# A change to a kernel

A Trainium2 kernel in raw Bass. Each change is traced through the code before it is run; then its result is given, and at the end why.

## The inputs

From the reference program:

~~~python
D_MODEL = 1024
BATCH = 1
SEQ = 512
DEPTH = 1
CHUNK = 64
Q_BLOCK = 128
PLE_DIM = 256
D_MIX = D_MODEL
D_ATTN = D_MIX // 2
D_CONV = D_MIX - D_ATTN
N_HEADS_A = 4
HEAD_DIM_V = D_ATTN // N_HEADS_A
HEAD_DIM_QK = HEAD_DIM_V // 2
CONV_WIDTH = 3
N_IN_PARTS = 8
D_IN = 4 * D_ATTN + 4 * D_CONV
EPS = 1e-6
SUBLN_EPS = 1e-5
DEPTH_2 = 2
N_MIXERS = 2
FOURIER_GROUPS = 4
FOURIER_GROUP_DIM = D_MODEL // FOURIER_GROUPS
RET_HEADS = 4
RET_QK_DIM = D_MODEL // RET_HEADS
RET_V_DIM = 2 * RET_QK_DIM
RET_CHUNK = 128
ROPE_BASE = 10000.0
D_FF = -(-8 * D_MODEL // (3 * 256)) * 256
_drawn_inputs = setup_inputs
def setup_inputs(seed=0):
    out = dict(first_inputs(seed))
    for name, value in second_inputs(seed + 1).items():
        if name != "x":
            out[name + "_2"] = value
    return out
def setup_inputs(seed=0):
    import zlib
    import numpy as np
    out = dict(_drawn_inputs(seed))
    spreads = {}
    factors = {'lambda_k1': 4.164,
     'lambda_q2': 4.39,
     'subln_gain': 6.354,
     'post_norm_gain': 4.275,
     'ple_norm_gain': 7.597,
     'b_ada_2': 5.312,
     'norm_mix_g_2': 44.333,
     'norm_ffn_g_2': 8.0,
     'final_norm_g_2': 8.049,
     'b_ada_final_2': 4.289}
    for name, (base, spread) in spreads.items():
        noise = np.random.default_rng([zlib.crc32(name.encode()), seed]).standard_normal(out[name].shape)
        drawn = base * np.exp(spread * noise) if base else spread * noise
        out[name] = __import__('jax').numpy.asarray(drawn.astype(out[name].dtype))
    for name, factor in factors.items():
        out[name] = (out[name] * factor).astype(out[name].dtype)
    return out
~~~

## The kernel

This version passes the check below. Parts that the changes do not touch are left out, as marked.

~~~python
import concourse.bass as bass
from concourse import mybir
from contextlib import ExitStack
P = 128
S = 512
D = 1024
KD = D // P
NH = 4
FF = 2816
FT = FF // P
NF = S // 2 + 2
HALF = (12, FT - 12)
TB = S // P
RING = 4
# ... lines 15 to 20 left out
SPLIT = {4: (6, 7), 5: (7,), 6: (4, 5, 6, 7), 7: (7,)}
# ... lines 22 to 33 left out
def gemm_order(K, M, ks=None, first_outer=True):
    ks = list(ks or range(K))
    out = []
    m0 = 0
    if first_outer:
        m0 = 4
        out += [(k, m) for k in ks[:-2] for m in range(4)]
        out += [(k, m) for m in range(4) for k in ks[-2:]]
    return out + [(k, m) for m in range(m0, M) for k in ks]
ATT_KS = (0, 1, 2, 4, 5, 6, 7, 3)
CH = {}
# ... lines 45 to 52 left out
TI = {}
# ... lines 54 to 60 left out
BANK, TURN = [], []
# ... lines 62 to 65 left out
    BANK[_t] = (0, 1, 2, 5, 6, 3, 4)[(_t - TI["out"]) % 7]
# ... lines 67 to 71 left out
    BANK[_t] = (_t - TI["ret"]) % 7
# ... lines 73 to 75 left out
AUX = {}
# ... lines 77 to 80 left out
    AUX[_name] = _c
# ... lines 82 to 95 left out
def build(nc, W, ADA, XT, PT, COLS, DIST, ROPE, DECAY, OUT):
    fp32, f32r = mybir.dt.float32, mybir.dt.float32r
    ALU, ACT, AX = mybir.AluOpType, mybir.ActivationFunctionType, mybir.AxisListType
    ctx = ExitStack()
    with ctx:
        def sb(name, shape, dt=fp32):
            return ctx.enter_context(nc.sbuf_tensor(name, shape, dt))
        def sem(name):
            return ctx.enter_context(nc.semaphore(name))
# ... lines 105 to 109 left out
        X = sb("X", [P, KD, S])
        a_hi = sb("a_hi", [P, KD, S], f32r)
        a_lo = sb("a_lo", [P, KD, S], f32r)
        b_hi = sb("b_hi", [P, 12, S], f32r)
        b_lo = sb("b_lo", [P, 12, S], f32r)
        sq = sb("sq", [P, 2, S])
        sqsum = sb("sqsum", [P, S])
        rinv = sb("rinv", [P, S])
        tmp = sb("tmp", [P, 2, S])
# ... lines 119 to 124 left out
        rcol = sb("rcol", [P, TB])
# ... lines 126 to 128 left out
        banks = ctx.enter_context(nc.psum_tensor("banks", [P, 8, 512], fp32))
        aux = banks[:, 7, :]
# ... lines 131 to 133 left out
        zero, eps6, eps5, neglam, gsub = (small[:, n:n + 1] for n in range(5))
# ... lines 135 to 146 left out
        Q, K, VB, ZA, dist, bias = (area(n) for n in range(6))
# ... lines 148 to 150 left out
        G = scr[:, 13 * S:14 * S + 2]
        lamt = scr[:, 15 * S:15 * S + 256]
        MIX, E = area(0, 8), area(8, 8)
# ... lines 154 to 159 stand in the diff
        HD = area(4, 2)
        FM = area(0, 4)
        FU = area(4, 4)
# ... lines 163 to 167 left out
        raw_in = [sem(f"raw_in{s}") for s in range(RING)]
        whi = sem("whi")
        wlo = sem("wlo")
        w_used = sem("w_used")
        ada_in = [sem(f"ada_in{s}") for s in range(ADA_RING)]
        ada_sum = sem("ada_sum")
        x_in = [sem(f"x_in{m}") for m in range(KD)]
        first_in, first_hi, rest_in = sem("first_in"), sem("first_hi"), sem("rest_in")
        cols_in, p_in, dist_in, rope_in, dec_in = (
            sem(n) for n in ("cols_in", "p_in", "dist_in", "rope_in", "dec_in"))
        const = sem("const")
        link_s = sem("dve_link")
        tile_ready, raw_ready, z_ready = sem("tile_ready"), sem("raw_ready"), sem("z_ready")
        pre_sum = sem("pre_sum")
        bank_read = [sem(f"bank_read{b}") for b in range(7)]
        aux_ready, aux_free = sem("aux_ready"), sem("aux_free")
        sq_ready, sq_added, r_ready = sem("sq_ready"), sem("sq_added"), sem("r_ready")
        res_done = sem("res_done")
        h_ready, h_hi, a_ready = sem("h_ready"), sem("h_hi"), sem("a_ready")
        lam_in, lam_e = sem("lam_in"), sem("lam_e")
        za_t, sc_ready, sc_read, nm_ready, ex_ready, w_ready = (
            sem(n) for n in ("za_t", "sc_ready", "sc_read", "nm_ready", "ex_ready", "w_ready"))
        v_hi, wt_hi, pv_ready, o_copied, o_sq, o_r, o_out, mix_hi, mix_ready = (
# ... lines 191 to 198 stand in the diff
            sem(n) for n in ("gt_s", "xh", "xl", "shift_hi", "shift_ready"))
        z_hi, f_low, f_sum, f_hi, f_ready = (sem(n) for n in ("z_hi", "f_low", "f_sum", "f_hi", "f_ready"))
        half_ready, half_read, half_sq, half_sum, half_stats, half_ln, half_r = (
            sem(n) for n in ("half_ready", "half_read", "half_sq", "half_sum", "half_stats", "half_ln", "half_r"))
        half_h, half_hi, half_a, half_scaled, half_done, fin = (
            sem(n) for n in ("half_h", "half_hi", "half_a", "half_scaled", "half_done", "fin"))
        hid_t, hid_hi, hid_ready = (sem(n) for n in ("hid_t", "hid_hi", "hid_ready"))
        x_scaled, x_done = sem("x_scaled"), sem("x_done")
        rot, rot_hi, rot_ready, v_mean, vv_hi, v_ready, gg_t, pd, pd_hi, y_sq, y_qs, y_r, y_f, y_hi, y_ready = (
            sem(n) for n in ("rot", "rot_hi", "rot_ready", "v_mean", "vv_hi", "v_ready", "gg_t", "pd", "pd_hi",
                             "y_sq", "y_qs", "y_r", "y_f", "y_hi", "y_ready"))
        out_done = sem("out_done")
# ... lines 211 to 217 left out
            return slice(7 * P, 8 * P) if s == 3 else slice(S * s, S * s + S - P * s)
        NORMS = dict(pre=0, post=1, ple=2, four=3, ffn0=4, rnorm=5, ffn1=6, final=7)
# ... lines 220 to 226 stand in the diff
            n = SPLIT[v].index(m)
            return banks[:, BANK[front_tile[v] + n] if v in front_tile else 6, FRONT]
        def back_of(t):
            return banks[:, BANK[t], BACK]
# ... lines 231 to 236 left out
        def read_out(ins, t):
            ins.then_inc(bank_read[BANK[t]], 1)
        def wait_read(eng, at, t):
            eng.wait_ge(bank_read[BANK[t]], at("bank", TURN[t] + 1))
        flat = At()
        @block.sync
        def _(sp):
            def load_w(at, c, first=False):
                if not first:
                    sp.wait_ge(wlo, at.pieces(c - RING + 1))
# ... lines 247 to 277 left out
            sp.dma_start(w_raw[:, 0, HT * 2:], W[0][:, HT * 2:]).then_inc(raw_in[0], 16)
# ... lines 279 to 282 left out
            sp.dma_start(cols[:, other_cols], COLS[:, other_cols]).then_inc(rest_in, 16)
# ... lines 284 to 295 left out
            until(CH["up1a"] + 10)
            turns(2 * KD // 4, 4, 1)
# ... lines 298 to 307 stand in the diff
                pool.wait_ge(whi, at("chunk", c + 1))
                for q in range(QUARTERS):
                    part = slice(q * QW, (q + 1) * QW)
                    pool.tensor_tensor(w_lo[:, c % RING, part], w_raw[:, c % RING, part],
                                       w_hi[:, c % RING, part].bitcast(fp32), ALU.subtract).then_inc(wlo, 1)
            for c in range(2):
                for q in range(QUARTERS):
# ... lines 315 to 317 left out
                    pool.tensor_tensor(w_lo[:, c, part], w_raw[:, c, part], w_hi[:, c, part].bitcast(fp32),
                                       ALU.subtract).then_inc(wlo, 1)
# ... lines 320 to 329 left out
        def _(act):
            act.dma_start(cols[:, early_cols], COLS[:, early_cols]).then_inc(cols_in, 16)
            def split_w(at, c, first=False, free=False):
                if c >= N_CHUNK:
                    return
                act.wait_ge(raw_in[c % RING], at("slot", 16 * (c // RING + 1)))
                if not first and not free:
                    act.wait_ge(w_used, at("chunk", c - RING + 1))
                act.activation(w_hi[:, c % RING, :], w_raw[:, c % RING, :], ACT.Copy).then_inc(whi, 1)
# ... lines 339 to 343 left out
            def rsqrt(u, n, eps, done, at=flat):
# ... lines 345 to 348 left out
                act.activation(rinv[:, :], rinv[:, :], ACT.Exp, scale=-0.5).then_inc(done, 1)
            def vector(g):
                return lambda m: mod[:, KD * g + m:KD * g + m + 1]
            def split_squares(v):
                for n, m in enumerate(SPLIT[v]):
                    act.wait_ge(half_read, SPLIT_AT[v] + n + 1)
                    act.activation(front_of(v, m), X[:, m, FRONT], ACT.Square).then_inc(half_sq, 1)
            def back_square(v, t0, m):
                residual_made(act, v, m)
                dst = sq[:, 1, BACK] if v == 7 else back_of(t0 + m)
                act.activation(dst, X[:, m, BACK], ACT.Square).then_inc(sq_ready, 1)
            def front_rsqrt(v):
                act.wait_ge(half_stats, v - 3)
                act.activation(rinv[:, FRONT], aux[:, FRONT], ACT.Ln, bias=eps6, scale=1.0 / D).then_inc(half_ln, 1)
                act.wait_ge(half_ln, v - 3)
                act.activation(rinv[:, FRONT], rinv[:, FRONT], ACT.Exp, scale=-0.5).then_inc(half_r, 1)
            def back_rsqrt(u):
                act.wait_ge(aux_ready, u + 1)
                act.activation(rinv[:, BACK], aux[:, BACK], ACT.Ln, bias=eps6, scale=1.0 / D).then_inc(aux_free, 1)
                act.wait_ge(aux_free, u + 1)
# ... lines 369 to 375 stand in the diff
                    hi(m, FRONT)
                split_squares(v)
# ... lines 378 to 409 left out
            for m in range(KD):
                act.wait_ge(x_in[m], 16)
                act.activation(a_hi[:, m, :], X[:, m, :], ACT.Identity, bias=zero,
                               scale=col("pre", m)).then_inc(h_hi, 1)
# ... lines 414 to 436 left out
            t0, c0 = TI["body"], CH["body"]
# ... lines 438 to 443 left out
            def weights_hi(at, b):
# ... lines 445 to 447 left out
                ins = act.activation(query_block(b_hi, b), src, ACT.Copy)
                if b == 3:
                    ins = act.activation(key_rows(b_hi)[:, key_row(3)], aux[:, 3 * P:S], ACT.Copy)
                ins.then_inc(wt_hi, 1)
            with act.Fori(0, NH) as i:
# ... lines 453 to 458 left out
                act.activation(tmp[:, 1, :], banks[:, 3, :], ACT.Tanh, scale=0.5).then_inc(za_t, 1)
                exps(at, 1)
                act.wait_ge(aux_ready, at("aux", AUX["body"] + 1))
                act.activation(b_hi[:, 8, :], aux, ACT.Copy).then_inc(v_hi, 1)
# ... lines 463 to 468 left out
                split_w(at, c0 + 10)
                weights_hi(at, 2)
                weights_hi(at, 3)
                act.wait_ge(z_ready, at("two", 2))
                act.activation(tmp[:, 1, :], banks[:, 3, :], ACT.Tanh, scale=0.5).then_inc(zc_t, 1)
# ... lines 474 to 481 stand in the diff
                split_w(at, c0 + 11)
                rsqrt(AUX["body"] + 5, P, eps5, o_r, at)
                act.wait_ge(o_out, at("one", 1))
                act.activation(b_hi[:, bass.ds(i, 1), :].rearrange("p a s -> p (a s)"), tmp[:, 0, :],
                               ACT.Copy).then_inc(mix_hi, 1)
            act.dma_start(PV, PT).then_inc(p_in, 16)
            act.wait_ge(p_in, 16)
            act.activation(b_hi[:, 8:10, :].rearrange("p k s -> p (k s)"), PV, ACT.Copy).then_inc(p_hi, 1)
            c0, t0 = CH["out"], TI["out"]
            for n in range(8):
                if n != 3:
                    split_w(flat, c0 + n + 4)
                if n >= 3:
                    for m in ((0, 1, 2, 3) if n == 3 else (n,)):
                        wait_tile(act, flat, t0 + m)
# ... lines 497 to 505 stand in the diff
                read_out(act.activation(E[:, m, :], banks[:, BANK[t], :], ACT.Copy), t)
            def x_high(m):
# ... lines 508 to 514 stand in the diff
            e_tile(3)
            for m in range(KD):
                x_high(m)
                if m < 4:
                    e_tile(m + 4)
                if m == 1:
                    split_w(flat, CH["ple"] + 4)
                if m == 4:
                    split_w(flat, CH["ple"] + 5)
# ... lines 524 to 529 stand in the diff
                        residual_made(act, v, m)
                    else:
                        wait_read(act, flat, t0)
                    dst = banks[:, BANK[t0 + m], :] if m else sqsum[:, :]
                    act.activation(dst, X[:, m, :], ACT.Square).then_inc(sq_ready, 1)
            def gate_tile(m):
                wait_tile(act, flat, t0 + m)
                bank = banks[:, BANK[t0 + m], :]
                act.activation(bank, bank, ACT.Tanh, scale=0.5).then_inc(gt_s, 1)
            def gate_post(m):
                act.wait_ge(x_new, KD + m + 1)
                dst = banks[:, BANK[t0 + m], :] if m else sqsum[:, :]
                act.activation(dst, X[:, m, :], ACT.Square).then_inc(sq_ready, 1)
                ins = act.activation(XH[:, m, :], X[:, m, :], ACT.Identity, bias=zero,
                                     scale=gs[:, KD + m:KD + m + 1])
                if m:
                    ins.then_inc(xh, 1)
                else:
                    read_out(ins, t0)
            for n in range(8):
# ... lines 550 to 556 stand in the diff
                if n == 3:
                    for m in range(4):
                        gate_tile(m)
                        if m == 0:
                            split_w(flat, c0 + n + 4)
# ... lines 562 to 569 left out
            act.wait_ge(aux_ready, AUX["four"] + 1)
            act.activation(rcol[:, :], aux[:, 0:TB], ACT.Ln, bias=eps6, scale=1.0 / D).then_inc(aux_free, 1)
            act.wait_ge(aux_free, AUX["four"] + 1)
            act.activation(rcol[:, :], rcol[:, :], ACT.Exp, scale=-0.5).then_inc(r_ready, 1)
            act.wait_ge(r_ready, NORMS["four"] + 1)
            c0, t1 = CH["dft1"], TI["dft1"]
            for z in range(2 * NH):
# ... lines 577 to 585 stand in the diff
            c0, t0 = CH["dft2"], TI["dft2"]
            for g in range(NH):
                if g == 2:
                    split_w(flat, c0 + 5)
                if g == 3:
                    split_w(flat, c0 + 6)
# ... lines 592 to 597 left out
                for n in range(2):
                    act.wait_ge(f_sum, 2 * g + n + 1)
                    act.activation(b_hi[:, 2 * g + n, :], FM[:, 2 * (g % 2) + n, :], ACT.Copy).then_inc(f_hi, 1)
            split_w(flat, c0 + 7)
            c0, t0 = CH["fout"], TI["fout"]
# ... lines 603 to 641 left out
            def down_last(K, m):
                order = gemm_order(K, KD)
# ... lines 644 to 657 left out
            def head(at, c, t):
                for n in range(3):
                    split_w(at, c + n + 4)
                for n in range(5):
# ... lines 662 to 667 left out
                    if n:
                        act.wait_ge(v_mean, at("four", n))
                        act.activation(b_hi[:, 3 + n, :], VR[:, (n - 1) % 2, :], ACT.Identity,
                                       bias=vmean[:, n - 1:n]).then_inc(vv_hi, 1)
# ... lines 672 to 693 left out
                def y_high(n):
                    act.wait_ge(y_f, at("four", n + 1))
                    act.activation(b_hi[:, 8 + n, :], Y[:, n, :], ACT.Copy, scale=0.5).then_inc(y_hi, 1)
# ... lines 697 to 707 left out
            c0, t0 = CH["retbody"], TI["retbody"]
            with act.Fori(0, NH - 1) as i:
                at = Head(i, **RB)
                act.dma_start(DEC, DECAY[bass.ds(i + 1, 1), :, :].rearrange("a p n -> (a p) n")).then_inc(dec_in, 16)
                keys_queries(at, c0, t0)
                for n in range(4):
# ... lines 714 to 726 stand in the diff
            front_rsqrt(7)
            def finish(m, scaled, part, done):
                act.wait_ge(scaled, m + 1)
                act.activation(X[:, m, part], X[:, m, part], ACT.Identity, bias=vector(12)(m)).then_inc(done, 1)
            for m in range(2):
                finish(m, half_scaled, FRONT, half_done)
            back_square(7, t0, KD - 1)
            for m in range(2, 4):
                finish(m, half_scaled, FRONT, half_done)
            back_rsqrt(AUX["final"])
            for m in range(4, KD):
                finish(m, half_scaled, FRONT, half_done)
# ... lines 739 to 745 stand in the diff
            def link(ins, at=flat):
                linked[0] += 1
                ins.then_inc(link_s, 1)
                dve.wait_ge(link_s, at("link", linked[0]))
            steps = [0]
            def ada(at=flat, k=1):
                for _ in range(k):
# ... lines 753 to 757 left out
                    if f == 0:
                        ins = dve.tensor_scalar(ada_acc[:, :], src, cact[:, 0:1], None, ALU.mult)
                    else:
                        dve.wait_ge(ada_sum, at("ada", a))
                        ins = dve.scalar_tensor_tensor(out=ada_acc[:, :], in0=src, scalar=cact[:, f:f + 1],
                                                       in1=ada_acc[:, :], op0=ALU.mult, op1=ALU.add)
                    ins.then_inc(ada_sum, 1)
            def ada_out(u, g, at=flat, bank=None):
# ... lines 766 to 771 left out
                if bank is None:
                    dve.tensor_tensor(dst, aux[:, 0:KD], b, ALU.add).then_inc(aux_free, 1)
                    return
                if bank == 6:
                    turned = banks[:, 6:8, :].rearrange("p a (f q) -> p (a f) q", q=P)
                    link(dve.tensor_reduce(ada_col, turned, AX.X, ALU.add), at)
                else:
                    for n, half in enumerate((bank, 7)):
                        turned = banks[:, half, :].rearrange("p (f q) -> p f q", q=P)
                        ins = dve.tensor_reduce(ada_col[:, 4 * n:4 * n + 4], turned, AX.X, ALU.add)
# ... lines 782 to 788 stand in the diff
                    dve.wait_ge(sq_added, added(v) + m - 1)
                dve.tensor_tensor(sqsum[:, :], sqsum[:, :], sq[:, m % 2, :], ALU.add).then_inc(sq_added, 1)
            def front_tile_made(v, m, g):
                dve.wait_ge(half_ready, SPLIT_AT[v] + SPLIT[v].index(m) + 1)
                dve.scalar_tensor_tensor(out=X[:, m, FRONT], in0=front_of(v, m),
                                         scalar=mod[:, KD * g + m:KD * g + m + 1], in1=X[:, m, FRONT],
# ... lines 795 to 800 left out
            def add_full(v, t0, m):
                dve.wait_ge(sq_ready, 8 * v + m + 1)
                wait_read(dve, flat, t0 + m - 1)
                read_out(dve.tensor_tensor(sqsum[:, :], sqsum[:, :], banks[:, BANK[t0 + m], :], ALU.add), t0 + m)
            def add_front(v, t0, m):
# ... lines 806 to 811 left out
                dve.tensor_tensor(sqsum[:, FRONT], sqsum[:, FRONT], front_of(v, m), ALU.add).then_inc(half_sum, 1)
            def add_back(v, t0, m):
                dve.wait_ge(sq_ready, 8 * v + m + 1)
# ... lines 815 to 823 stand in the diff
                low, full = [half_h, half_hi, half_a], [h_ready, h_hi, a_ready]
                def mult(m, part):
                    base = KH * (a - 1) if part is FRONT else 8 * a
# ... lines 827 to 839 stand in the diff
                    back_tile_made(v, t0, 4, g)
                    add_back(v, t0, 4)
# ... lines 842 to 884 left out
            def residual(at, t, m, g, kept=False):
                wait_tile(dve, at, t)
                ins = dve.scalar_tensor_tensor(out=X[:, m, :], in0=banks[:, BANK[t], :],
# ... lines 888 to 932 left out
            link(dve.tensor_scalar(gple, col("ple", 0, KD), 0.5, None, ALU.mult))
# ... lines 934 to 941 left out
            A0 = AUX["body"]
# ... lines 943 to 962 left out
            def weights_lo(at, b):
                n = (b + 1) * P
                dve.wait_ge(wt_hi, at("unit", b + 1))
                src = aux[:, 0:min(n, 3 * P)].rearrange("p (s q) -> p s q", q=P)
                ins = dve.tensor_tensor(query_block(b_lo, b), src, query_block(b_hi, b).bitcast(fp32), ALU.subtract)
                if b == 3:
                    last = key_row(3)
                    ins = dve.tensor_tensor(key_rows(b_lo)[:, last], aux[:, 3 * P:S],
                                            key_rows(b_hi)[:, last].bitcast(fp32), ALU.subtract)
                ins.then_inc(aux_free, 1)
# ... lines 973 to 981 left out
            with dve.Fori(0, NH) as i:
# ... lines 983 to 1014 left out
                link(dve.tensor_scalar(tmp[:, 0, :], G[:, 0:S], tap[0], None, ALU.mult), at)
                for j in (1, 2):
                    link(dve.scalar_tensor_tensor(out=tmp[:, 0, :], in0=G[:, j:j + S], scalar=tap[j],
                                                  in1=tmp[:, 0, :], op0=ALU.mult, op1=ALU.add), at)
                    if j == 1:
# ... lines 1020 to 1027 stand in the diff
                read_out(dve.scalar_tensor_tensor(out=sq[:, 1, :], in0=tmp[:, 1, :], scalar=1.0, in1=banks[:, 3, :],
# ... lines 1029 to 1036 stand in the diff
                dve.scalar_tensor_tensor(out=b_lo[:, bass.ds(i + 4, 1), :].rearrange("p a s -> p (a s)"),
                                         in0=tmp[:, 0, :], scalar=0.5,
                                         in1=b_hi[:, bass.ds(i + 4, 1), :].rearrange("p a s -> p (a s)").bitcast(fp32),
                                         op0=ALU.mult, op1=ALU.subtract).then_inc(mix_ready, 1)
                ada(at, 2)
                dve.wait_ge(o_r, at("one", 1))
                dve.wait_ge(o_copied, at("one", 1))
# ... lines 1044 to 1048 left out
                dve.wait_ge(o_out, at("one", 1))
                dve.tensor_tensor(b_lo[:, bass.ds(i, 1), :].rearrange("p a s -> p (a s)"), tmp[:, 0, :],
                                  b_hi[:, bass.ds(i, 1), :].rearrange("p a s -> p (a s)").bitcast(fp32),
                                  ALU.subtract).then_inc(mix_ready, 1)
# ... lines 1053 to 1058 left out
            dve.tensor_tensor(b_lo[:, 8:10, :].rearrange("p k s -> p (k s)"), PV,
                              b_hi[:, 8:10, :].rearrange("p k s -> p (k s)").bitcast(fp32),
                              ALU.subtract).then_inc(p_ready, 1)
            t0 = TI["out"]
            for n in range(8):
                if n >= 3:
                    for m in ((0, 1, 2, 3) if n == 3 else (n,)):
                        dve.wait_ge(sq_ready, 8 + m + 1)
                        read_out(dve.tensor_copy(MIX[:, m, :], banks[:, BANK[t0 + m], :]), t0 + m)
# ... lines 1068 to 1078 stand in the diff
                                  ALU.subtract).then_inc(xg_ready, 1)
            dve.wait_ge(r_ready, 2)
            for m in range(KD):
                wait_read(dve, flat, t0 + m)
                link(dve.tensor_tensor(tmp[:, m % 2, :], MIX[:, m, :], rinv[:, :], ALU.mult))
                dve.scalar_tensor_tensor(out=X[:, m, :], in0=tmp[:, m % 2, :], scalar=col("post", m), in1=X[:, m, :],
                                         op0=ALU.mult, op1=ALU.add).then_inc(x_new, 1)
                if m:
                    xg_lo(m - 1)
                if m == 2:
                    ada_out(AUX["ada4"], 4)
# ... lines 1090 to 1096 stand in the diff
            scale_columns(1, col("mix", 0, KD), 1)
            for m in range(4, KD):
                wait_read(dve, flat, t1 + m)
# ... lines 1100 to 1103 left out
            dve.scalar_tensor_tensor(out=shift_hl[:, :, 1], in0=mod[:, 0:KD], scalar=float(S),
                                     in1=shift_hl[:, :, 0].bitcast(fp32), op0=ALU.mult,
                                     op1=ALU.subtract).then_inc(shift_ready, 1)
            def xg_low(m):
# ... lines 1108 to 1111 left out
                dve.scalar_tensor_tensor(out=XL[:, m, :], in0=X[:, m, :], scalar=gs[:, KD + m:KD + m + 1],
                                         in1=XH[:, m, :].bitcast(fp32), op0=ALU.mult,
                                         op1=ALU.subtract).then_inc(xl, 1)
# ... lines 1115 to 1119 left out
            for m in range(KD):
# ... lines 1121 to 1124 left out
                dve.tensor_tensor(X[:, m, :], X[:, m, :], bank, ALU.add).then_inc(x_new, 1)
# ... lines 1126 to 1128 left out
                    xg_low(m - 1)
            add_gate_square(KD - 1)
            xg_low(KD - 1)
# ... lines 1132 to 1139 stand in the diff
                                                   op0=ALU.mult, op1=ALU.subtract)
                read_out(ins, td + z)
            dve.wait_ge(aux_ready, AUX["fshift"] + 1)
            parts = aux[:, 0:8 * NH].rearrange("p (g n) -> p g n", n=8)
            link(dve.tensor_reduce(corr[:, 0:NH], parts[:, :, 0:2], AX.X, ALU.add))
            link(dve.tensor_copy(corr[:, NH:2 * NH], corr[:, 0:NH]))
            dve.tensor_reduce(corr[0:1, NH:2 * NH], parts[0:1, :, 2:4], AX.X, ALU.add).then_inc(aux_free, 1)
            dve.wait_ge(aux_free, AUX["fshift"] + 1)
            ada(k=2)
            t0 = TI["dft2"]
            def fourier_lo(g):
                for n in range(2):
                    dve.wait_ge(f_hi, 2 * g + n + 1)
                    dve.tensor_tensor(b_lo[:, 2 * g + n, :], FM[:, 2 * (g % 2) + n, :],
                                      b_hi[:, 2 * g + n, :].bitcast(fp32), ALU.subtract).then_inc(f_ready, 1)
# ... lines 1155 to 1399 left out
        def _(pe):
            pos = [0, 0]
            def chunk_begins(at, width, fine=False, waits=True):
                c, q = pos
                slot = c % RING
# ... lines 1405 to 1505 left out
            def gemm(at, t0, M, ks, rhs, ready=None, first_outer=True, hook=None, norm=None, begun=0, split=None,
                     signal=tile_ready):
                seen, opened = set(), set()
                order = gemm_order(len(ks), M, ks, first_outer)
                n_of = {}
                if begun:
                    order = order[4 * begun:]
                    opened = set(range(4))
                    n_of = {m: begun for m in range(4)}
                if split:
                    order = [(k, m) for k, m in order if m not in SPLIT[split]]
# ... lines 1517 to 1551 left out
            def rhs_a(k):
                return a_hi[:, k, :], a_lo[:, k, :]
            def rhs_b(k):
                return b_hi[:, k, :], b_lo[:, k, :]
            def stats(at, u):
# ... lines 1557 to 1569 stand in the diff
                for f in range(KD):
                    mm = pe.matmul(aux[:, f:f + 1], ada_acc[:, f * P:(f + 1) * P], ones[:, 0:1], start=True, stop=True)
                mm.then_inc(aux_ready, 1)
            def ada_turn(at, u, g, bank):
                pe.wait_ge(ada_sum, at("ada", KD * (g + 1)))
                pe.wait_ge(aux_free, at("aux", u))
# ... lines 1576 to 1582 left out
            A0, t0 = AUX["body"], TI["body"]
# ... lines 1584 to 1628 left out
                transpose_w(at, 2)
                body_head(at, 7, lambda n: transpose_w(at, 3) if n == 6 else None)
            def body_tail(at, n):
# ... lines 1632 to 1645 stand in the diff
                    scores(flat, 0)
            gemm(flat, t0, 4, range(KD), rhs_a, lambda k: pe.wait_ge(a_ready, k + 1), hook=first_hook, norm=0,
                 signal=raw_ready)
# ... lines 1649 to 1667 left out
            def out_hook(n):
                body_tail(last, n)
                if n == 31:
                    pe.wait_ge(aux_free, AUX["body"] + 7 * NH)
            gemm(flat, TI["out"], KD, ATT_KS, rhs_b, mix_wait, hook=out_hook)
            pe.wait_ge(p_ready, 1)
            def gemm_e(t0):
                for m in range(KD):
                    wait_bank(flat, t0 + m)
# ... lines 1677 to 1683 stand in the diff
            def gate_wait(k):
# ... lines 1685 to 1691 stand in the diff
            def rinv_columns():
                wait_read(pe, flat, TI["gate"] + KD - 1)
                pe.wait_ge(aux_free, AUX["four"])
                for tt in range(TB):
                    mm = pe.matmul(aux[:, tt:tt + 1], sqsum[:, tt * P:(tt + 1) * P], ones[:, 0:1], start=True, stop=True)
                mm.then_inc(aux_ready, 1)
            def shift_columns():
                pe.wait_ge(shift_ready, 1)
                pe.wait_ge(aux_free, AUX["fshift"])
# ... lines 1701 to 1732 left out
            td, t1 = t0, TI["dft2"]
            c0 = CH["dft2"]
            begun = set()
            def table(g, tt, cos):
                c, half = c0 + 2 * cos + tt // 2, tt % 2
# ... lines 1738 to 1816 left out
            def token_major(at, t0):
                for k in range(KD):
                    for tt in range(TB):
# ... lines 1820 to 1828 left out
                        pe.matmul(out, a_lo[:, k, c], wh, start=False, stop=False)
                        mm = pe.matmul(out, a_hi[:, k, c], wh, start=False, stop=(k == KD - 1))
                        if k == KD - 1:
# ... lines 1832 to 1839 stand in the diff
                gemm(at, t, 1, range(KD), rhs_a, None, False)
                ts = t + 1
                for s in range(TB):
# ... lines 1843 to 1928 left out
def tables():
# ... lines 1930 to 1932 left out
    scale = (S * 256) ** -0.5
# ... lines 1934 to 1980 left out
    build(nc, OUT=out, **aps)
    r = run(nc, [{f"in_{k}": v for k, v in data.items()}], core_ids=[0])
    return r.results[0]["out"].transpose(2, 1, 0).reshape(1, S, D)
~~~

## The check

Each version is built for the chip and then run in the instruction-level simulator with its race detector on. The run must end, and the outputs must be finite and agree with the reference within bounds. A version can fail by a data race, a semaphore race, a deadlock, NaN or inf, wrong values, a read of memory that it has not written, or a refusal by the build. The simulator fills memory that was never written with NaN and refuses most reads of bytes that still belong to an earlier tile. The race detector takes semaphore waits and drains, with what follows from them, as order. Queue order serves between TensorE's matmuls and transposes, except in the row-tile case below; on another engine it does not order a compute instruction's write after an earlier compute instruction's read, whatever the distance. It also counts as data races, when nothing orders them, two engines on one PSUM bank and 32-partition quadrant, reads included; two matmuls from different row tiles of one tiling mode into one bank and quadrant; and two Pool instructions in which different Q7 cores both read or both write the same 16 partitions, the cores being counted from each operand's start partition. A wait on an engine's compute instruction covers its earlier compute instructions. Most reads of SBUF or PSUM bytes last written under another tensor's name are refused, padding included.

## Change 1, to the kernel above

~~~diff
--- before.py
+++ after.py
@@ -154,6 +154,8 @@
         PV = scr[:, 16 * S:18 * S]
         XH, XL = b_hi, b_lo
         RPRE, RPRE2 = area(16), area(17)
+        def normed_of(m, part):
+            return tmp[:, m % 2, part] if part is FRONT else banks[:, 4 + m % 2, part]
         KQ = ada_raw[:, :, :].rearrange("p a (b s) -> p (a b) s", s=S)
         T2 = area(0, 2)
         SG = area(2, 2)
@@ -191,8 +193,7 @@
             sem(n) for n in ("v_hi", "wt_hi", "pv_ready", "o_copied", "o_sq", "o_r", "o_out", "mix_hi",
                              "mix_ready"))
         zc_t, cv_out = sem("zc_t"), sem("cv_out")
-        o_sum, o_rest, y_sum, y_rest = (sem(n) for n in ("o_sum", "o_rest", "y_sum", "y_rest"))
-        sum_hi, sum_lo = sem("sum_hi"), sem("sum_lo")
+        y_sum, y_rest, sum_hi, sum_lo = (sem(n) for n in ("y_sum", "y_rest", "sum_hi", "sum_lo"))
         p_hi, p_ready = sem("p_hi"), sem("p_ready")
         x_new, xg_hi, xg_ready, e_ready = (sem(n) for n in ("x_new", "xg_hi", "xg_ready", "e_ready"))
         gt_s, xh, xl, shift_hi, shift_ready = (
@@ -220,7 +221,7 @@
         def col(name, n=0, k=1):
             return cols[:, COL[name] + n:COL[name] + n + k]
         def added(v):
-            return (0, 6, 13, 20, 20, 26, 32, 38)[v]
+            return (0, 6, 13)[v]
         FRONT, BACK = slice(0, HT), slice(HT, S)
         front_tile = {4: TI["fout"] + 1, 6: TI["retout"]}
         def front_of(v, m):
@@ -298,10 +299,11 @@
             until(N_CHUNK)
             assert pos == [N_CHUNK, N_ADA * KD], pos
             for done, count, part, first, last in ((half_done, 4, FRONT, 0, 4), (half_done, 8, FRONT, 4, 8),
-                                                   (x_done, 2, BACK, 0, 2), (x_done, 4, BACK, 2, 4), (fin, 2, BACK, 6, 8)):
+                                                   (x_done, 2, BACK, 0, 2), (x_done, 4, BACK, 2, 4),
+                                                   (x_done, 5, BACK, 4, 5), (fin, 1, BACK, 6, 7)):
                 sp.wait_ge(done, count)
                 sp.dma_start(OUT[:, first:last, part], X[:, first:last, part]).then_inc(out_done, 16)
-            sp.wait_ge(out_done, 6 * 16)
+            sp.wait_ge(out_done, 8 * 16)
         @block.gpsimd
         def _(pool):
             def lo_part(at, c, first=False):
@@ -369,7 +371,7 @@
                 act.activation(rinv[:, BACK], rinv[:, BACK], ACT.Exp, scale=-0.5).then_inc(r_ready, 1)
             def split_norm(v, a, u, t0, shift, c):
                 def hi(m, part):
-                    act.activation(a_hi[:, m, part], tmp[:, m % 2, part], ACT.Identity,
+                    act.activation(a_hi[:, m, part], normed_of(m, part), ACT.Identity,
                                    bias=shift(m)).then_inc(half_hi if part is FRONT else h_hi, 1)
                 def front(m):
                     act.wait_ge(half_h, KH * (a - 1) + m + 1)
@@ -474,8 +476,6 @@
                 act.wait_ge(pv_ready, at("one", 1))
                 act.activation(sq[:, 0, :], banks[:, 4, :], ACT.Copy).then_inc(o_copied, 1)
                 act.activation(sqsum[:, :], banks[:, 4, :], ACT.Square).then_inc(o_sq, 1)
-                act.wait_ge(o_sq, at("one", 1))
-                act.activation(b_hi[:, 8, :], sqsum[:, :], ACT.Copy).then_inc(o_sum, 1)
                 act.wait_ge(cv_out, at("one", 1))
                 act.activation(b_hi[:, bass.ds(i + 4, 1), :].rearrange("p a s -> p (a s)"), tmp[:, 0, :], ACT.Copy,
                                scale=0.5).then_inc(mix_hi, 1)
@@ -497,9 +497,6 @@
                         square(flat, 1, m, banks[:, BANK[t0 + m], :])
                         if n == 3 and m == 0:
                             split_w(flat, c0 + n + 4)
-            def sum_high(n, v):
-                act.wait_ge(sq_added, added(v) + 7)
-                act.activation(b_hi[:, 10, :], sqsum[:, :], ACT.Copy).then_inc(sum_hi, 1)
             def e_tile(m):
                 t = TI["ple"] + m
                 wait_tile(act, flat, t)
@@ -508,7 +505,6 @@
                 act.wait_ge(x_new, m + 1)
                 act.activation(a_hi[:, m, :], X[:, m, :], ACT.Copy).then_inc(xg_hi, 1)
             e_tile(0)
-            sum_high(0, 1)
             e_tile(1)
             rsqrt(AUX["post"], D, eps6, r_ready)
             e_tile(2)
@@ -524,6 +520,9 @@
             for m in range(KD):
                 square(flat, 2, m, E[:, m, :])
             c0, t0 = CH["gate"], TI["gate"]
+            def sum_high():
+                act.wait_ge(sq_added, added(2) + 7)
+                act.activation(b_hi[:, 10, :], sqsum[:, :], ACT.Copy).then_inc(sum_hi, 1)
             def residual_squares(v, t0, ms):
                 for m in ms:
                     if m:
@@ -550,7 +549,7 @@
                 if n not in (3, 7):
                     split_w(flat, c0 + n + 4)
                 if n == 0:
-                    sum_high(1, 2)
+                    sum_high()
                 if n == 1:
                     act.activation(shift_hl[:, :, 0], mod[:, 0:KD], ACT.Copy, scale=float(S)).then_inc(shift_hi, 1)
                     rsqrt(AUX["ple"], D, eps6, r_ready)
@@ -577,9 +576,8 @@
                 wait_tile(act, flat, t1 + z)
                 for h in range(2):
                     half, tt = slice(2 * P * h, 2 * P * (h + 1)), 2 * (z % 2) + h
-                    ins = act.activation(a_hi[:, z, half], banks[:, BANK[t1 + z], half], ACT.Identity, bias=zero,
-                                         scale=rcol[:, tt:tt + 1])
-                ins.then_inc(z_hi, 1)
+                    act.activation(a_hi[:, z, half], banks[:, BANK[t1 + z], half], ACT.Identity, bias=zero,
+                                   scale=rcol[:, tt:tt + 1]).then_inc(z_hi, 1)
                 if z == 3:
                     act.wait_ge(aux_ready, AUX["fshift"] + 1)
                     split_w(flat, c0 + 4, free=True)
@@ -714,13 +712,10 @@
                     split_w(at, c0 + 4 + n + 4)
                 head(at, c0 + 8, t0 + 12)
             c0, t0 = CH["retout"], TI["retout"]
-            order = gemm_order(4, KD)
             act.preload_act_table_set("natural_log_exp_and_others")
-            for n in range(4):
-                if n < 2:
-                    split_w(flat, c0 + n + 4)
-                residual_squares(6, t0, [m for m in range(KD) if m not in SPLIT[6]
-                                         and max(q for q, (k, mm) in enumerate(order) if mm == m) // 8 == n])
+            split_w(flat, c0 + 4)
+            residual_squares(6, t0, [m for m in range(KD) if m not in SPLIT[6]])
+            split_w(flat, c0 + 5)
             swiglu(1, 7, t0)
             t0 = TI["down1b"]
             split_squares(7)
@@ -739,7 +734,9 @@
             for m in range(KD - 2):
                 finish(m, x_scaled, BACK, x_done)
             act.wait_ge(x_done, KD - 2)
-            act.dma_start(OUT[:, 4:6, BACK], X[:, 4:6, BACK]).then_inc(out_done, 16)
+            act.dma_start(OUT[:, 5, BACK], X[:, 5, BACK]).then_inc(out_done, 16)
+            act.wait_ge(fin, 2)
+            act.dma_start(OUT[:, 7, BACK], X[:, 7, BACK]).then_inc(out_done, 16)
         @block.vector
         def _(dve):
             linked = [0]
@@ -782,7 +779,7 @@
                     link(ins, at)
                 dve.tensor_tensor(dst, ada_col, b, ALU.add).then_inc(aux_free, 1)
             def add_square(v, m):
-                if m in (-1, 0) or (v, m) == (0, KD - 1):
+                if m < 1:
                     return
                 dve.wait_ge(sq_ready, 8 * v + m + 1)
                 if m >= 2:
@@ -815,9 +812,11 @@
                 wait_read(dve, flat, t0 + m - 1)
                 read_out(dve.tensor_tensor(sqsum[:, BACK], sqsum[:, BACK], back_of(t0 + m), ALU.add), t0 + m)
             def front_end(v, t0, g):
+                if v != 6:
+                    add_full(v, t0, SPLIT[v][0] - 1)
                 for m in SPLIT[v]:
                     front_tile_made(v, m, g)
-                    if m == SPLIT[v][0]:
+                    if (v, m) == (6, SPLIT[6][0]):
                         add_full(v, t0, m - 1)
                     add_front(v, t0, m)
             def split_norm(name, v, a, shift, t0, g, gain_of):
@@ -827,13 +826,13 @@
                     up, _, done = low if part is FRONT else full
                     if m >= 2:
                         dve.wait_ge(done, base + m - 1)
-                    dve.scalar_tensor_tensor(out=tmp[:, m % 2, part], in0=X[:, m, part], scalar=gain_of(m),
+                    dve.scalar_tensor_tensor(out=normed_of(m, part), in0=X[:, m, part], scalar=gain_of(m),
                                              in1=rinv[:, part], op0=ALU.mult, op1=ALU.mult).then_inc(up, 1)
                 def lo(m, part):
                     base = KH * (a - 1) if part is FRONT else 8 * a
                     _, hi, done = low if part is FRONT else full
                     dve.wait_ge(hi, base + m + 1)
-                    dve.scalar_tensor_tensor(out=a_lo[:, m, part], in0=tmp[:, m % 2, part], scalar=shift(m),
+                    dve.scalar_tensor_tensor(out=a_lo[:, m, part], in0=normed_of(m, part), scalar=shift(m),
                                              in1=a_hi[:, m, part].bitcast(fp32), op0=ALU.add,
                                              op1=ALU.subtract).then_inc(done, 1)
                 if v == 6:
@@ -1020,8 +1019,8 @@
                         weights_lo(at, 2)
                 wait_read(dve, at, t0 + 4)
                 link(dve.tensor_tensor(tmp[:, 0, :], tmp[:, 0, :], VB, ALU.mult), at)
+                weights_lo(at, 3)
                 ada(at, 1)
-                weights_lo(at, 3)
                 scale_gate(at, 7)
                 ada(at, 1)
                 dve.wait_ge(zc_t, at("one", 1))
@@ -1029,8 +1028,6 @@
                                                   op0=ALU.add, op1=ALU.mult), t0 + 7)
                 wait_read(dve, at, t0 + 7)
                 dve.tensor_tensor(tmp[:, 0, :], tmp[:, 0, :], sq[:, 1, :], ALU.mult).then_inc(cv_out, 1)
-                dve.wait_ge(o_sum, at("one", 1))
-                dve.tensor_tensor(b_lo[:, 8, :], sqsum[:, :], b_hi[:, 8, :].bitcast(fp32), ALU.subtract).then_inc(o_rest, 1)
                 ada(at, 1)
                 dve.wait_ge(mix_hi, at("two", 1))
                 dve.wait_ge(cv_out, at("one", 1))
@@ -1068,11 +1065,6 @@
                         add_square(1, m)
                 ada(k=(1, 1, 1, 1, 1, 2, 1, 0)[n])
             t1 = TI["ple"]
-            def sum_low(n):
-                dve.wait_ge(sum_hi, n + 1)
-                dve.tensor_tensor(b_lo[:, 10, :], sqsum[:, :], b_hi[:, 10, :].bitcast(fp32),
-                                  ALU.subtract).then_inc(sum_lo, 1)
-            sum_low(0)
             def xg_lo(m):
                 dve.wait_ge(xg_hi, m + 1)
                 dve.tensor_tensor(a_lo[:, m, :], X[:, m, :], a_hi[:, m, :].bitcast(fp32),
@@ -1090,7 +1082,9 @@
             xg_lo(KD - 1)
             for m in range(KD):
                 add_square(2, m)
-            sum_low(1)
+            dve.wait_ge(sum_hi, 1)
+            dve.tensor_tensor(b_lo[:, 10, :], sqsum[:, :], b_hi[:, 10, :].bitcast(fp32),
+                              ALU.subtract).then_inc(sum_lo, 1)
             t0 = TI["gate"]
             dve.wait_ge(r_ready, 3)
             dve.wait_ge(aux_free, AUX["body"] + 7 * NH)
@@ -1132,8 +1126,8 @@
             td = TI["dft1"]
             dve.wait_ge(r_ready, NORMS["four"] + 1)
             for z in range(2 * NH):
-                dve.wait_ge(z_hi, z + 1)
                 for h in range(2):
+                    dve.wait_ge(z_hi, 2 * z + h + 1)
                     half, tt = slice(2 * P * h, 2 * P * (h + 1)), 2 * (z % 2) + h
                     ins = dve.scalar_tensor_tensor(out=a_lo[:, z, half], in0=banks[:, BANK[td + z], half],
                                                    scalar=rcol[:, tt:tt + 1], in1=a_hi[:, z, half].bitcast(fp32),
@@ -1557,13 +1551,10 @@
                 if u > 0:
                     pe.wait_ge(aux_free, at("aux", u))
                 pe.matmul(aux, ones, sqsum[:, :], start=True, stop=True).then_inc(aux_ready, 1)
-            def sum_of(slot):
+            def split_stats(at, u, slot):
+                pe.wait_ge(aux_free, at("aux", u))
                 pe.matmul(aux, ones_r[:, :], b_lo[:, slot, :], start=True, stop=False)
                 pe.matmul(aux, ones_r[:, :], b_hi[:, slot, :], start=False, stop=True).then_inc(aux_ready, 1)
-            def norm_stats(n, name):
-                pe.wait_ge(sum_lo, n + 1)
-                pe.wait_ge(aux_free, AUX[name])
-                sum_of(10)
             def ada_columns(at, u, g):
                 pe.wait_ge(ada_sum, at("ada", KD * (g + 1)))
                 pe.wait_ge(aux_free, at("aux", u))
@@ -1632,14 +1623,13 @@
                 if n == 2:
                     values(at)
                 if n == 9:
-                    pe.wait_ge(o_rest, at("one", 1))
-                    pe.wait_ge(aux_free, at("aux", A0 + 5))
-                    sum_of(8)
+                    pe.wait_ge(o_sq, at("one", 1))
+                    stats(at, A0 + 5)
                 if n == 14:
                     ada_turn(at, A0 + 6, 0, 4)
             per = dict(chunk=8, tile=8, bank=2, aux=7, unit=4, one=1, two=2, eight=8, ada=8)
             def first_hook(n):
-                if n == 19:
+                if n == 20:
                     pe.wait_ge(pre_sum, 1)
                     stats(flat, AUX["pre"])
                 if n == 29:
@@ -1677,7 +1667,8 @@
                     for k in range(2):
                         mul(flat, BANK[t0 + m], b_hi[:, 8 + k, :], b_lo[:, 8 + k, :], k == 0, k == 1, k == 1)
                     if m == 2:
-                        norm_stats(0, "post")
+                        pe.wait_ge(sq_added, added(1) + 7)
+                        stats(flat, AUX["post"])
                     if m == 3:
                         ada_columns(flat, AUX["ada4"], 4)
             gemm_e(TI["ple"])
@@ -1685,7 +1676,8 @@
                 pe.wait_ge(xg_ready, k + 1)
             def gate_hook(n):
                 if n == 30:
-                    norm_stats(1, "ple")
+                    pe.wait_ge(sum_lo, 1)
+                    split_stats(flat, AUX["ple"], 10)
             gemm(flat, TI["gate"], KD, range(KD), rhs_a, gate_wait, True, gate_hook)
             t0, c0 = TI["dft1"], CH["dft1"]
             slot = c0 % RING
@@ -1832,8 +1824,7 @@
                             mm.then_inc(tile_ready, 1)
             def group_stats(at):
                 pe.wait_ge(y_rest, at("one", 1))
-                pe.wait_ge(aux_free, at("aux", AUX["ret"]))
-                sum_of(4)
+                split_stats(at, AUX["ret"], 4)
             def head(at, t):
                 token_major(at, t)
                 t += 4
~~~

### Trace

1. The hunks, in order.
- `normed_of` puts the BACK part of a normed tile in `banks[:, 4 + m % 2, part]` and leaves FRONT in `tmp`.
- Semaphores `o_sum`, `o_rest` are dropped, and `sum_hi`, `sum_lo` are kept.
- `added` shrinks to `(0, 6, 13)`.
- Output DMAs are cut finer: six on SP, two on ACT, final wait 8*16.
- ACT `hi` reads `normed_of`.
- The ACT body loses the copy of `sqsum` into `b_hi[:, 8]`.
- `sum_high` remains for v=2 only.
- `z_hi` is raised once per half instead of once per z.
- In retout, `split_w` and the squares are regrouped.
- `add_square` returns on `m < 1`.
- `front_end` moves `add_full` ahead of the front tiles for v != 6.
- DVE `mult` and `lo` use `normed_of`.
- `weights_lo(at, 3)` moves ahead of one `ada`.
- `sum_low` is reduced to one use.
- DVE dft1 waits on `2 * z + h + 1` inside the h loop.
- PE: `sum_of` and `norm_stats` become `split_stats`; body and post use the fp32 `stats`; the pre hook moves from 19 to 20.

2. Does `normed_of` in PSUM let two engines meet on a bank? For m=0 DVE writes bank 4, then raises h_ready. ACT `hi(0)` reads bank 4 for `a_hi`, then raises h_hi, and `lo(0)` waits `hi` at base+1 before it reads bank 4. Meanwhile m=1 uses bank 5. At m=2 `mult` waits `done` at base+1, which is lo(0), itself after hi(0). At m=7, bank 5, it waits base+6, which is lo(5). So DVE and ACT alternate per bank. The PSUM operands are fp32, at most one PSUM input each, on engines that may reach PSUM. The next gemm's first four tiles and their banks lie partly in left-out lines. For `ret`, `(_t - TI["ret"]) % 7` gives banks 0 to 3 for them, and tile 4 needs every k. The other consumers cannot be settled from the printed lines.

3. Do the output DMAs add up? SP issues (half_done 4), (half_done 8), (x_done 2), (x_done 4), (x_done 5) and (fin 1): six. ACT issues slices 5 and 7: two. That makes 8*16 = 128. BACK slices 0-1, 2-3, 4, 5, 6, 7 are each covered once. ACT waits x_done 6 for slice 5 and fin 2 for slice 7. The count closes, taking `fin` as raised by tiles 6 and 7 in turn, as the former wait `fin, 2` for slices 6:8 has it.

4. Is `sqsum` safe in the body once the copy is gone? ACT writes `sqsum` with `o_sq`; PE waits `o_sq` at one,1 and `stats` waits `aux_free` before `pe.matmul(aux, ones, sqsum...)`. ACT then runs `rsqrt(AUX["body"] + 5, ...)`, which waits for that aux_ready, so its next write of `sqsum` comes after the PE read. Bank 4 is rewritten by `ada_turn` at n=14; its ACT readers are `o_copied` and `o_sq`, both covered by the `o_sq` wait. The removed `o_rest` wait carried no other printed read of bank 4. This place closes.

5. Post statistics: PE waits `sq_added` at added(1)+7 = 13. DVE adds m=1..7 for v=1, giving 6+7 = 13. The v=2 adds overwrite `sqsum` only after `x_new` work gated by `r_ready` 2, which follows the statistics. For v=2 `sum_high` waits 13+7 = 20, and `sum_hi` reaches 1, `sum_lo` 1. The count 6 for v=0 depends on whether a left-out caller passes (0, 7); the removed guard touched only that call, and the separate `pre_sum` handles the pre sum. The printed lines do not decide it. `added` is indexed with 1 and 2 in the printed calls; later norms add through `read_out`, not `sq_added`.

6. `front_end` for v=4: SPLIT[4][0]-1 = 5, so `add_full` of tile 5 runs before front tile 6. It waits sq_ready 38 and bank_read of tile 4. ACT's square of tile 5 is a full-tile square and does not depend on the front tiles in the printed lines. `weights_lo(at, 3)` moved earlier still waits wt_hi 4, which ACT raises before its `zc` work. No cycle appears.

7. Now dft1. ACT for each z runs h=0 and h=1:
`act.activation(a_hi[:, z, half], banks[:, BANK[t1 + z], half], ...).then_inc(z_hi, 1)`.
DVE runs `dve.wait_ge(z_hi, 2 * z + h + 1)` and then reads `in0=banks[:, BANK[td + z], half]`. At z=0, ACT's h=0 finishes and z_hi = 1. ACT goes straight on to h=1, reading columns 256 to 511 of BANK[td], with no wait between. DVE's wait for 1 passes, and it reads columns 0 to 255 of the same bank. Does some line hold either back?

8. `t1` and `td` are both TI["dft1"], so the bank is the same. All 128 partitions are read by both, so all four quadrants coincide. ACT has no wait between its two halves. DVE's only wait is z_hi at 1; `r_ready` at NORMS["four"]+1 was raised by ACT before the loop. The halves differ only in columns. The Trainium skill's page on PSUM says that ScalarE reading together with VectorE reading one bank × quadrant collides, disjoint columns included. In the old form z_hi rose only after h=1, and the wait z+1 kept DVE out until both ACT reads had finished.

9. Middle trip z=4: DVE's wait 9 is met by ACT's h=0 alone, while ACT's h=1 (raising 10) reads the same bank. Last trip z=7: wait 15 against the activation that raises 16. The final count 16 meets the final wait 16, so nothing hangs. The pair is unordered on every trip.

10. Weighing: the hand-overs in steps 3, 4, 5 and 6 show no cycle or missing bytes in the printed lines; the gemm banks of step 2 and the v=0 count of step 5 stay partly unseen. The dft1 pair is certain, since no ordering edge exists between ACT's h=1 read and DVE's h=0 read of one bank. The forecast is a data race in the form of a PSUM bank conflict.

Verdict before the run: it fails with a data race (chance of passing: 3 in 100).

### Result

The version failed with a data race.

~~~text
PsumBankConflict: PSUM bank conflict (core 0): DVE READ(banks) and the earlier Activation READ(banks) both use PSUM bank 5, partitions 0-31, and nothing orders them: the earlier instruction is Activation instruction #234 and engine DVE is only synchronized with Activation instructions through #233.
Prior Instruction I-1034 : ACT Activation out=[dt.float32r@a_hi_set+256:[[4096, 128], [1, 256]]] in=[dt.float32@banks_set+2816:[[4096, 128], [1, 256]], dt.float32@small_set:[[72, 128], [1, 1]], dt.float32@rcol_set+1:[[4, 128], [1, 1]], 0] func=ActivationFunctionType.Identity  update:S[z_hi]++1
Current Instruction I-2751 : DVE TensorScalarPtr wait:S[z_hi]>=1 out=[dt.float32r@a_lo_set:[[4096, 128], [1, 256]]] in=[dt.float32@banks_set+2560:[[4096, 128], [1, 256]], dt.float32@rcol_set:[[4, 128], [1, 1]], dt.float32@a_hi_set:[[4096, 128], [1, 256]]] op0=AluOpType.mult reverse0=False op1=AluOpType.subtract reverse1=False apply_transpose=False is_tensor_scalar_addr=False is_scalar_tensor_tensor=True is_tensor_tensor_scan=False negate_second_output=False 
~~~

## Trying a fix

Steps 7 and 8 found it. Bank 5 starts at element 2560: DVE I-2751, with `z_hi`>=1, reads `z` 0's first half there, while Activation #234 (I-1034) reads from 2816 and DVE is synchronized only through #233.

~~~diff
--- before.py
+++ after.py
@@ -1128,5 +1128,5 @@
             for z in range(2 * NH):
                 for h in range(2):
-                    dve.wait_ge(z_hi, 2 * z + h + 1)
+                    dve.wait_ge(z_hi, 2 * z + 2)
                     half, tt = slice(2 * P * h, 2 * P * (h + 1)), 2 * (z % 2) + h
                     ins = dve.scalar_tensor_tensor(out=a_lo[:, z, half], in0=banks[:, BANK[td + z], half],
~~~

For each `z` DVE now starts only after both of ACT's half reads, and ACT goes on to the next tile's bank. The last wait is 16, the last count 16, and ACT waits for none of these DVE reads within a tile, so no cycle arises. Per-half increments stay. The remaining risk is later code that the first run did not reach, chiefly `normed_of` in banks 4 and 5 against tiles whose banks are left out. Chance of passing: 80 in 100.

The patched version passed the check.

The passing run confirms the cause: waiting for `2 * z + 2` closes the fault, and it was not run on a chip. This cures it and adds no order beyond what two engines on one bank need. It gives up the early start of DVE on a first half, so the separate `z_hi` increment for that half releases nothing in DVE's loop. "ACT goes on to the next tile's bank" rests on left-out `BANK` lines.

## Why change 1 failed

The deciding rule is on the Trainium skill's PSUM page: accesses by two engines to one bank and quadrant at the same time collide, reads included; the check reports such a pair when nothing orders it. Before the change, one increment per tile and the wait for `z + 1` kept VectorE out. By that page, reads that overlap raise `PSUM_COLLISION` on trn2 and mostly return wrong data, so a chip is exposed when these reads overlap. This kernel on a chip: not run.

The trace in hindsight. Steps 7 and 8 decided it, and both runs agree with them. Step 9's counts recompute as 9 and 10 at z=4, and 15 and 16 at z=7.

Step 4 rested on the wait inside `rsqrt`, which is left out. Step 3 took the increments of `fin` as given, step 2 left the later users of banks 4 and 5 open, and step 5 left the v=0 count open. Its clause that later norms add through `read_out` is too broad: the add in `add_front` raises `half_sum`, which is not `sq_added` either.

The patched version keeps all the other hunks, and the increment per half as well, so within the check these doubts are settled together; no run tested one hunk alone.

To carry over. When a completion increment is moved from a whole PSUM tile to its halves, check whether the producer still reads or writes the same bank and quadrant for the next half while the consumer on another engine starts; disjoint columns do not separate them.
